# A change to a kernel

A Trainium2 kernel in raw Bass for eight cores. Each change is traced through the code before it is run; then its result is given, and at the end why.

## The inputs

From the reference program:

~~~python
D_MODEL = 1024
BATCH = 8
SEQ = 2048
DEPTH = 1
DEC_BATCH = 128
DEC_SEQ = 8
PAST_LEN = 16384
RET_HEADS = 4
RET_DK = 128
RET_DV = 128
RET_QK_W = RET_HEADS * RET_DK
RET_V_W = RET_HEADS * RET_DV
RET_CHUNK = 128
ROPE_BASE = 10000.0
SSM_W = D_MODEL // 2
SSM_GROUP = 16
SSM_GROUPS = SSM_W // SSM_GROUP
SSM_STATE = 64
DT_MIN = 1e-3
DT_MAX = 1e-1
D_FF = 4 * D_MODEL
N_BRANCH = 2
EPS = 1e-6
IN_SPLITS = (RET_QK_W, 2 * RET_QK_W, 2 * RET_QK_W + RET_V_W, 2 * RET_QK_W + 2 * RET_V_W,
             2 * RET_QK_W + 2 * RET_V_W + SSM_W, 2 * RET_QK_W + 2 * RET_V_W + SSM_W + D_MODEL)
IN_COLS = 2 * RET_QK_W + 2 * RET_V_W + SSM_W + N_BRANCH * D_MODEL
def setup_inputs(seed: int = 0) -> dict:
    key = jax.random.key(seed)
    ks = jax.random.split(key, 28)
    f32 = jnp.float32
    nrm = lambda k, shape, s: jax.random.normal(k, shape, f32) * s
    n_idx = jnp.arange(SSM_STATE, dtype=f32)
    lam_re = -0.5 + nrm(ks[10], (DEPTH, SSM_GROUPS, SSM_STATE), 0.01)
    lam_im = math.pi * n_idx[None, None, :] + nrm(ks[11], (DEPTH, SSM_GROUPS, SSM_STATE), 0.01)
    log_dt = jax.random.uniform(ks[12], (DEPTH, SSM_GROUPS), f32, math.log(DT_MIN), math.log(DT_MAX))
    return {
        'x_prompt': nrm(ks[0], (BATCH, SEQ, D_MODEL), 1.0),
        'x_sample': nrm(ks[1], (DEC_BATCH, DEC_SEQ, D_MODEL), 1.0),
        'c_prompt': nrm(ks[2], (BATCH, D_MODEL), 1.0),
        'c_sample': nrm(ks[3], (DEC_BATCH, D_MODEL), 1.0),
        'state_ret': nrm(ks[4], (DEPTH, DEC_BATCH, RET_HEADS, RET_DK, RET_DV), 1.0),
        'state_ssm_re': nrm(ks[5], (DEPTH, DEC_BATCH, SSM_GROUPS, SSM_STATE), 0.5),
        'state_ssm_im': nrm(ks[6], (DEPTH, DEC_BATCH, SSM_GROUPS, SSM_STATE), 0.5),
        'w_ada': nrm(ks[7], (DEPTH, D_MODEL, 6 * D_MODEL), D_MODEL ** -0.5),
        'b_ada': nrm(ks[8], (DEPTH, 6 * D_MODEL), 0.02),
        'norm1_g': 1.0 + nrm(ks[9], (DEPTH, D_MODEL), 0.02),
        'norm2_g': 1.0 + nrm(ks[13], (DEPTH, D_MODEL), 0.02),
        'w_in': nrm(ks[14], (DEPTH, D_MODEL, IN_COLS), D_MODEL ** -0.5),
        'ssm_lambda_re': lam_re,
        'ssm_lambda_im': lam_im,
        'ssm_log_dt': log_dt,
        'ssm_b_re': nrm(ks[15], (DEPTH, SSM_GROUPS, SSM_STATE, SSM_GROUP), (2 * SSM_GROUP) ** -0.5),
        'ssm_b_im': nrm(ks[16], (DEPTH, SSM_GROUPS, SSM_STATE, SSM_GROUP), (2 * SSM_GROUP) ** -0.5),
        'ssm_c_re': nrm(ks[17], (DEPTH, SSM_GROUPS, SSM_GROUP, SSM_STATE), (2 * SSM_STATE) ** -0.5),
        'ssm_c_im': nrm(ks[18], (DEPTH, SSM_GROUPS, SSM_GROUP, SSM_STATE), (2 * SSM_STATE) ** -0.5),
        'ssm_d': nrm(ks[19], (DEPTH, SSM_GROUPS, SSM_GROUP), 1.0),
        'w_glu': nrm(ks[20], (DEPTH, SSM_W, SSM_W), SSM_W ** -0.5),
        'w_br': nrm(ks[21], (DEPTH, RET_V_W, D_MODEL), RET_V_W ** -0.5),
        'w_bs': nrm(ks[22], (DEPTH, SSM_W, D_MODEL), SSM_W ** -0.5),
        'w_out': nrm(ks[23], (DEPTH, D_MODEL, D_MODEL), D_MODEL ** -0.5),
        'w_up': nrm(ks[24], (DEPTH, D_MODEL, D_FF), D_MODEL ** -0.5),
        'w_down': nrm(ks[25], (DEPTH, D_FF, D_MODEL), D_FF ** -0.5),
        'norm_f_g': 1.0 + nrm(ks[26], (D_MODEL,), 0.02),
    }
~~~

## The kernel

This version passes the check below. Parts that the changes do not touch are left out, as marked.

~~~python
import math
from contextlib import ExitStack
import numpy as np
import concourse.bass as bass
import concourse.mybir as mybir
from concourse.bass_utils import run_bass_kernel_spmd
F32 = mybir.dt.float32
BF16 = mybir.dt.bfloat16
I32 = mybir.dt.int32
AF = mybir.ActivationFunctionType
ALU = mybir.AluOpType
MUL, ADD, SUB = ALU.mult, ALU.add, ALU.subtract
D = 1024
# ... lines 14 to 17 left out
NT = 17
# ... lines 19 to 64 left out
    for T in range(NT):
# ... lines 66 to 93 left out
def build_program(cd):
# ... lines 95 to 127 left out
    hTd = dint("hTd", [NT, 128, D], BF16)
    retd = dint("retd", [NT, 128, 512], BF16)
    uTd_ = dint("uTd", [4, 32, 128, 64], BF16)
    uDd = dint("uDd", [32, 128, 16], BF16)
    ysd = dint("ysd", [4, 32, 128, 64], BF16)
# ... lines 133 to 138 left out
    with es:
# ... lines 140 to 206 left out
        yg = AR.alloc([2, 512], BF16)
# ... lines 208 to 215 left out
        hT2 = [AR.alloc([8, 128], BF16) for _ in range(2)]
# ... lines 217 to 227 left out
        retT2 = [AR.alloc([4, 128], BF16) for _ in range(2)]
# ... lines 229 to 273 left out
        htmp = yg.rearrange("p a b -> p (a b)").bitcast(F32)
# ... lines 275 to 345 left out
        n_hT = sem("n_hT")
        d_hTs = [sem("d_hTs%d" % i) for i in range(2)]
# ... lines 348 to 372 left out
        r_retT = sem("r_retT")
        d_rts = [sem("d_rts%d" % i) for i in range(2)]
# ... lines 375 to 392 left out
        s_gl = sem("s_gl")
        d_yw = sem("d_yw")
# ... lines 395 to 414 left out
        d_gt1 = sem("d_gt1")
# ... lines 416 to 457 left out
        def s_ended(it):
            return s_begun(it - 2)
# ... lines 460 to 468 left out
        def pe_program(e):
# ... lines 470 to 483 left out
            def front_1(T):
                if T == 0:
                    e.wait_ge(c_ident, 2)
                if T >= 1:
                    e.wait_ge(n_hT, T)
# ... lines 489 to 491 left out
            def qk_1(T):
                hT = hT2[T % 2]
                e.wait_ge(n_hT, T + 1)
                e.wait_ge(d_wQK, 16)
                for j in range(2):
# ... lines 497 to 500 left out
                    if s_begun(T - 1) is not None:
# ... lines 502 to 508 left out
            def vg_1(T):
                hT = hT2[T % 2]
                e.wait_ge(d_wVG, 16)
                for j in range(2):
# ... lines 513 to 520 left out
                    if s_ended(T - 1) is not None:
                        e.wait_ge(s_gl, 2 * s_ended(T - 1) + 1 + j)
# ... lines 523 to 527 left out
            def u_1(T):
                hT = hT2[T % 2]
# ... lines 530 to 560 left out
            def scores_1(T):
                e.wait_ge(r_qkT, T + 1)
                e.wait_ge(n_hT, min(T + 3, NT))
# ... lines 564 to 566 left out
            def ret_1(T):
# ... lines 568 to 577 left out
                if T != PD:
# ... lines 579 to 586 left out
                    if T >= 1:
                        e.wait_ge(r_retT, min(T, NT - 2))
# ... lines 589 to 602 left out
            def ret_dec():
                e.wait_ge(r_oTs, 1)
                e.wait_ge(r_retT, PD)
# ... lines 606 to 649 left out
            def state_S5(s, b):
                u, hf = s // 2, s % 2
                e.wait_ge(d_U8[hf], 16 * (u + 1))
                if s == 0:
                    e.wait_ge(t_wstc, 4)
                for part in range(2):
                    for gi in range(8):
                        gl = hf * 8 + gi
                        for gh in range(2):
                            hs = slice(64 * gh, 64 * gh + 64)
                            ins = e.matmul(bank(b + part)[hs, gi * 64:(gi + 1) * 64], lhsT=Wst[:, part, gl, hs], rhs=U8[hf][:, gh, gi, :], start=True, stop=True)
                    ins.then_inc(s_D, 1)
            def out_S5(s, b):
                hf = s % 2
# ... lines 664 to 667 left out
                for gi in range(8):
                    gl = hf * 8 + gi
                    o = [bank(b + gh)[:, gi * 64:(gi + 1) * 64] for gh in range(2)]
                    for gh, hs in H2:
                        e.matmul(o[gh], lhsT=Toep[:, gh * 16 + gl, :], rhs=U8[hf][:, gh, gi, :], start=True, stop=False)
# ... lines 673 to 710 left out
            for T in range(NT):
# ... lines 712 to 736 left out
                if s_begun(T) is not None:
# ... lines 738 to 740 left out
                if s_ended(T) is not None:
                    e.wait_ge(r_vb, T + 1)
                    e.wait_ge(r_gs, T + 1)
                    out_S5(s_ended(T), 2)
# ... lines 745 to 750 left out
            def gate_r(T):
                hT = hT2[(T + 1) % 2]
                e.wait_ge(d_hTl[(T + 1) % 2], 16 * (T // 2 + 1))
                e.wait_ge(d_wG, 32)
                for hh in range(2):
                    if T >= 1:
                        e.wait_ge(p_ms, 2 * (T - 1) + 1 + hh)
                    else:
                        e.wait_ge(r_rt, 2 * NT - 1 + hh)
                        if s_begun(16) is not None:
# ... lines 761 to 767 left out
            def gate_s(T):
                hT = hT2[(T + 1) % 2]
                for hh in range(2):
# ... lines 771 to 775 left out
                    if T >= 1 and s_begun(16 + T) is not None:
# ... lines 777 to 783 left out
            def front_2(T, b):
                if b == 4:
                    e.wait_ge(p_cr, 2 * (T + 1) + 2)
                    if s_ended(16 + T + 2) is not None:
                        e.wait_ge(s_gl, 2 * s_ended(16 + T + 2) + 1)
# ... lines 789 to 791 left out
            def out_2(T):
                if T >= 1:
                    e.wait_ge(p_ba, T)
                else:
                    e.wait_ge(r_retf, NT)
                    e.wait_ge(r_retT, NT - 1)
                e.wait_ge(p_mrg, 2 * T + 2)
                e.wait_ge(d_wout, 16)
                for hf in range(2):
                    for k in range(8):
                        ins = e.matmul(bank(6 + hf), lhsT=mrg2[T % 2][:, k, :], rhs=wout[:, k, hf * 512:(hf + 1) * 512], start=k == 0, stop=k == 7)
                ins.then_inc(p_out, 1)
            def branch_r(T):
                e.wait_ge(d_rtl[T % 2], 16 * (T // 2 + 1))
                e.wait_ge(d_wbr, 16)
                for hh in range(2):
                    if T >= 2 and hh == 0:
                        e.wait_ge(n_hT, NT + T - 1)
                    if hh == 1 and glu_of(17 + T)[0] is not None:
# ... lines 811 to 821 left out
                    if s_ended(16 + T) is not None:
                        e.wait_ge(s_gl, 2 * s_ended(16 + T) + 1 + hh)
                    if T == 1 and hh == 0:
                        e.wait_ge(r_retT, NT)
# ... lines 826 to 830 left out
            def branch_s(T):
                u, j = unit_of(T)
                e.wait_ge(d_wbs, 16)
                if u is None:
# ... lines 835 to 854 left out
            for T in range(NT):
# ... lines 856 to 860 left out
                if T == 1:
                    e.wait_ge(p_cr, 1)
                    if s_ended(17) is not None:
                        e.wait_ge(s_gl, 2 * s_ended(17) + 1)
# ... lines 865 to 867 left out
                if T >= 1 and (glu_of(it)[0] is not None or it == IT_GLUD):
                    e.wait_ge(p_cr, 2 * T)
                    if s_ended(it - 1) is not None:
                        e.wait_ge(s_gl, 2 * s_ended(it - 1) + 2)
# ... lines 872 to 883 left out
                if s_begun(it) is not None:
# ... lines 885 to 887 left out
                if s_ended(it) is not None:
                    e.wait_ge(p_cr, 2 * T + 2)
                    out_S5(s_ended(it), 4)
            out_2(16)
            front_2(15, 0)
            def up_F(T):
                e.wait_ge(d_h2[T % 2], 16 * (T // 2 + 1))
                for f4 in range(8):
# ... lines 896 to 904 left out
                    for fi in range(4):
                        f = f4 * 4 + fi
                        for k in range(8):
                            ins = e.matmul(bank(2 + i % 4)[:, fi * 128:(fi + 1) * 128], lhsT=wup[k][:, f * 128:(f + 1) * 128], rhs=hT2[T % 2][:, k, :], start=k == 0, stop=k == 7)
                    ins.then_inc(f_up, 1)
            F_ORDER = list(range(16, 32)) + list(range(16))
            def down_F(T):
                e.wait_ge(f_ga, T)
                e.wait_ge(f_hid, 8 * T + 8)
                for hf in range(2):
                    for i, f in enumerate(F_ORDER):
                        ins = e.matmul(bank(6 + hf), lhsT=hid2[T % 2][:, f, :], rhs=wdn(f)[:, hf * 512:(hf + 1) * 512], start=i == 0, stop=i == 31)
                ins.then_inc(f_dn, 1)
            def down_F01():
                e.wait_ge(p_ba, NT)
                e.wait_ge(n_hT, 2 * NT)
                e.wait_ge(f_hid, 16)
                for c in range(4):
                    e.wait_ge(d_wdn[c], 32 if c < 3 else 48)
                    for T in range(2):
                        for hf in range(2):
                            for i in range(c * 8, c * 8 + 8):
                                f = F_ORDER[i]
                                ins = e.matmul(bank((6 if T == 0 else 0) + hf), lhsT=hid2[T][:, f, :], rhs=wdn(f)[:, hf * 512:(hf + 1) * 512], start=i == 0, stop=i == 31)
# ... lines 929 to 951 left out
        def act_program(e):
# ... lines 953 to 970 left out
            def front_hT(n, b, scale_, shift_, dst):
                e.wait_ge(n_tp, n + 1)
                for k in range(8):
                    ins = e.activation(out=dst[:, k, :], in_=bankbf(b)[:, k * 128:(k + 1) * 128], func=AF.Identity, scale=scale_[:, k, 0:1], bias=shift_[:, k, 0:1])
                ins.then_inc(n_hT, 1)
            def hT_1(T):
                if T == 0:
                    e.wait_ge(m_A, 4)
                if T >= 2:
                    e.wait_ge(r_u, T - 1)
                    e.wait_ge(d_hTs[T % 2], 16 * (T // 2))
                front_hT(T, 5, A1, sh1, hT2[T % 2])
            def vb_1(T):
                e.wait_ge(r_z, 4 * T + 3)
                if T >= 2:
                    if T != PD:
                        e.wait_ge(r_bkv, prompts_before(T - 1))
                    if T == PD + 2:
                        e.wait_ge(r_oT, 1)
                e.copy(out=vbd if T == PD else vb2[T % 2], in_=bank(2)).then_inc(r_vb, 1)
            def tg_1(T):
                e.wait_ge(r_z, 4 * T + 4)
                if T >= 2:
                    e.wait_ge(r_retf, T - 1)
                e.activation(out=gs2[T % 2], in_=bank(3), func=AF.Tanh, scale=0.5).then_inc(r_tg, 1)
            def qkT_1(T):
                e.wait_ge(r_bt, T + 1)
                if T >= 1:
                    if T - 1 == PD:
                        e.wait_ge(r_oT, 1)
                    else:
                        e.wait_ge(r_bkv, prompts_before(T))
                e.copy(out=qkT.rearrange("p a b -> p (a b)"), in_=bankbf(4)).then_inc(r_qkT, 1)
            def retT_1(T, b):
                e.wait_ge(r_brt, T + 1)
                if T >= 2:
                    e.wait_ge(d_rts[T % 2], 16 * (T // 2))
                e.copy(out=retT2[T % 2].rearrange("p a b -> p (a b)"), in_=bankbf(b)[:, 0:512]).then_inc(r_retT, 1)
            def uT_1(T):
                u, j = unit_of(T)
                e.wait_ge(r_u, T + 1)
                src = bank(6).rearrange("p (c t n) -> p c t n", c=4, t=8)
                if u is None:
                    e.copy(out=uTd.rearrange("p c (t n) -> p c t n", t=8), in_=src).then_inc(r_uT, 1)
                else:
                    if j == 0 and u >= 1:
                        e.wait_ge(d_uw, 16 * u)
                    e.copy(out=uT.rearrange("p c (t n) -> p c t n", t=8)[:, :, :, j * 16:(j + 1) * 16], in_=src).then_inc(r_uT, 1)
            def squares_1(T):
                e.wait_ge(r_bo, T + 1)
                if T >= 1:
                    e.wait_ge(r_ms4, T)
                b = 4 if T == PD else 7
                if T >= 2:
                    e.wait_ge(d_rts[T % 2], 16 * (T // 2))
                for h in range(4):
                    ins = e.activation(out=retT2[T % 2][:, h, :], in_=bank(b)[:, h * 128:(h + 1) * 128], func=AF.Square, accum_out=stat[:, 8 + h:9 + h])
                ins.then_inc(r_ss, 1)
            def Rb_1(T):
                i = prompts_before(T)
                e.wait_ge(r_Rf, i + 1)
                if i >= 1:
                    e.wait_ge(r_bo, T + 1)
                e.copy(out=Rb, in_=Rf).then_inc(r_Rb, 1)
            def Dsb_S5(s, b):
                for part in range(2):
                    e.wait_ge(s_D, 2 * s + 1 + part)
                    if s >= 1:
                        e.wait_ge(s_Z, s)
                        e.wait_ge(s_Y, 2 * s)
                    e.copy(out=Dsb[:, part, :], in_=bank(b + part)).then_inc(s_Dc, 1)
            def gelu_S5(s, b):
                for gh in range(2):
                    e.wait_ge(s_y, 2 * s + 1 + gh)
                    if s >= 1:
                        e.wait_ge(d_yw, 16 * s)
                    e.activation(out=yg[:, gh, :], in_=bank(b + gh), func=AF.Gelu_apprx_tanh).then_inc(s_gl, 1)
            def tgl_2(i, b):
                e.wait_ge(p_glu, i + 1)
                if i >= 1:
                    e.wait_ge(p_ssmg, i)
                e.activation(out=tgl, in_=bank(b), func=AF.Tanh, scale=0.5).then_inc(p_tgl, 1)
            def front2_hT(T, b):
                if T >= 1:
                    e.wait_ge(d_h2s, 16 * T)
                else:
# ... lines 1057 to 1070 stand in the diff
                    tgl_2(T - 13, 7)
                vb_1(T)
                tg_1(T)
# ... lines 1074 to 1079 stand in the diff
                    e.wait_ge(r_oT, 1)
                    e.copy(out=oTs, in_=bank(7)).then_inc(r_oTs, 1)
                if T in (1, 2):
                    for gq in range(2):
                        i = 2 * (T - 1) + gq
                        e.wait_ge(t_wst, i + 1)
                        e.copy(out=Wst[:, T - 1, gq * 8:(gq + 1) * 8, :].rearrange("p g q -> p (g q)"), in_=bankbf(gq)).then_inc(t_wstc, 1)
                if 2 <= T <= 5:
                    for kq in (2 * T - 4, 2 * T - 3):
                        e.wait_ge(t_Kd, kq + 1)
                        src = bank(2 + kq % 2)[0:16, :].rearrange("p (g c) -> p g c", g=4)
                        e.copy(out=Kb[0:16, kq * 4:(kq + 1) * 4, 0:112], in_=src[:, :, 0:112]).then_inc(t_Ka, 1)
                if T == 4:
                    e.wait_ge(t_dve, N_CL)
                    e.wait_ge(t_pool, N_POOL)
                    e.wait_ge(t_wst, 4)
                    for part in range(2):
                        e.copy(out=CL[:, part].rearrange("p g (m l) -> p g m l", l=8), in_=Cl[:, part].rearrange("p g l m -> p g m l")).then_inc(t_CL, 1)
                if T == 7:
                    e.wait_ge(d_toep, 128)
                    for i in range(4):
                        g = slice(8 * i, 8 * i + 8)
                        e.copy(out=Toep[:, g, :].rearrange("p g (m l) -> p g m l", l=8), in_=Ttmp[:, g, :].rearrange("p g (l m) -> p g m l", l=8)).then_inc(t_Tp, 1)
                if s_begun(T) is not None:
# ... lines 1104 to 1109 stand in the diff
                    e.wait_ge(e_y, 1)
                    e.wait_ge(d_uDw, 16)
                    for gh in range(2):
                        e.activation(out=ygd[:, gh * 256:(gh + 1) * 256], in_=bank(2 + gh)[:, 0:256], func=AF.Gelu_apprx_tanh).then_inc(e_gl, 1)
                if T >= 1 and T - 1 != PD:
                    Rb_1(T - 1)
            def tr_2(T):
                for hh in range(2):
                    e.wait_ge(p_gr, 2 * T + 1 + hh)
                    if T >= 1:
                        e.wait_ge(p_cr, 2 * (T - 1) + 1 + hh)
                    elif hh == 0:
                        e.wait_ge(r_qr, 2 * NT)
                    e.activation(out=trb[:, hh * 4:(hh + 1) * 4, :].rearrange("p a b -> p (a b)"), in_=bank(hh), func=AF.Tanh, scale=0.5).then_inc(p_tr, 1)
            def ts_2(T):
                for hh in range(2):
                    e.wait_ge(p_gs, 2 * T + 1 + hh)
                    if T >= 1:
                        e.wait_ge(p_ms, 2 * (T - 1) + 1 + hh)
                    e.activation(out=tsb[:, hh * 4:(hh + 1) * 4, :].rearrange("p a b -> p (a b)"), in_=bank(2 + hh), func=AF.Tanh, scale=0.5).then_inc(p_ts, 1)
            def sq_2(T):
                n = NT + T
                e.wait_ge(p_x1, T + 1)
                e.wait_ge(n_ms, n - 1)
                e.activation(out=battn.bitcast(BF16)[:, 0:D], in_=x2[n % 2], func=AF.Square, accum_out=stat[:, n % 2:n % 2 + 1]).then_inc(n_sq, 1)
            for T in range(NT):
                it = NT + T
                tr_2(T)
                if T == 0:
                    qkT_1(16)
                    retT_1(15, 6)
                if T == 1:
                    retT_1(16, 4)
                if T >= 2:
                    front2_hT(T - 2, 4)
                if T >= 1:
                    if it == IT_GLUD:
                        tgl_2(8, 5)
                    elif glu_of(it)[0] is not None:
# ... lines 1149 to 1154 stand in the diff
                if s_begun(it) is not None:
# ... lines 1156 to 1161 stand in the diff
                for f4 in range(8):
                    i = 8 * T + f4
                    e.wait_ge(f_up, i + 1)
                    if i >= 2:
                        e.wait_ge(f_hid, i - 1)
                    else:
                        e.wait_ge(p_bs, 2 * NT)
                    e.activation(out=rl2[i % 2], in_=bank(2 + i % 4), func=AF.Relu).then_inc(f_rl, 1)
            def end_F(T):
                e.wait_ge(f_x2, T + 1)
                if T >= 1:
                    e.wait_ge(n_ms, 2 * NT + T)
                else:
                    e.wait_ge(p_mrg, 2 * NT)
                e.activation(out=hbB, in_=junkB, func=AF.Square, accum_out=stat[:, 24:25]).then_inc(n_sq, 1)
            up_F(0)
            front2_hT(16, 1)
            up_F(1)
            end_F(0)
            up_F(2)
            end_F(1)
            for T in range(2, NT):
                if T + 1 < NT:
                    up_F(T + 1)
                end_F(T)
        def dve_program(e):
            e.wait_ge(d_cT, 32)
            e.memset(nhalf, -0.5).then_inc(c_ident, 1)
            e.wait_ge(d_ident, 16)
            e.tensor_copy(out=identb, in_=ident).then_inc(c_ident, 1)
            steps = [0]
            def done(ins):
                ins.then_inc(t_dve, 1)
                steps[0] += 1
                e.wait_ge(t_dve, steps[0])
            def tt_(o, a, b, op):
                done(e.tensor_tensor(out=o, in0=a, in1=b, op=op))
            def ts_(o, a, s1, s2, o0, o1=None):
                if o1 is None:
                    done(e.tensor_scalar(out=o, in0=a, scalar1=s1, scalar2=None, op0=o0))
                else:
                    done(e.tensor_scalar(out=o, in0=a, scalar1=s1, scalar2=s2, op0=o0, op1=o1))
            def stt_(o, a, s, b, o0, o1):
                done(e.scalar_tensor_tensor(out=o, in0=a, scalar=s, in1=b, op0=o0, op1=o1))
            def angle(dst, src, shift):
                ts_(tA[5], src, shift, None, ADD)
                ts_(tI, tA[5], 1.0 / TWO_PI, None, MUL)
                done(e.tensor_copy(out=tA[6], in_=tI))
                stt_(dst, tA[6], -TWO_PI, tA[5], MUL, ADD)
                ts_(dst, dst, 3.1415925, -3.1415925, ALU.min, ALU.max)
            def powers():
                e.wait_ge(d_s5p, 48)
                e.wait_ge(t_exp, 1)
                tt_(tA[1], lamr, tA[0], MUL)
                tt_(tA[2], lami, tA[0], MUL)
                assert steps[0] == N_LDT, steps
                angle(tA[7], tA[2], 0.0)
                angle(tA[12], tA[2], math.pi / 2.0)
                assert steps[0] == N_ANG, steps
                e.wait_ge(t_exp, 6)
                tt_(PW[:, 0, 1, :], tA[3], tA[9], MUL)
                tt_(PW[:, 1, 1, :], tA[3], tA[8], MUL)
                done(e.memset(PW[:, 0, 0, :], 1.0))
                done(e.memset(PW[:, 1, 0, :], 0.0))
                for l0, n in ((1, 1), (2, 2), (4, 4)):
                    a = [PW[:, c, 1:1 + n, :] for c in range(2)]
                    b = [PW[:, c, l0, :].unsqueeze(1).to_broadcast([128, n, 16]) for c in range(2)]
                    o = [PW[:, c, l0 + 1:l0 + 1 + n, :] for c in range(2)]
                    t = [x[:, 0:16 * n].rearrange("p (l g) -> p l g", l=n) for x in tB]
                    tt_(t[0], a[0], b[0], MUL)
                    tt_(t[1], a[1], b[1], MUL)
                    tt_(t[2], a[0], b[1], MUL)
                    tt_(t[3], a[1], b[0], MUL)
                    tt_(o[0], t[0], t[1], SUB)
                    tt_(o[1], t[2], t[3], ADD)
                assert steps[0] == N_PW, steps
                for l in range(8):
                    done(e.tensor_copy(out=PWr[:, :, l, :], in_=PW[:, :, 8 - l, :]))
            def input_factor():
# ... lines 1241 to 1266 left out
            def prods(hf, tab, wr, wi):
                g = slice(8 * hf, 8 * hf + 8)
# ... lines 1269 to 1272 left out
            def state_weights(hf):
                p, w, t = prods(hf, PW, EB[:, 0], EB[:, 1])
                o = [Wall[:, c, 8 * hf:8 * hf + 8, :].rearrange("p g (m l) -> p g l m", l=8) for c in range(2)]
# ... lines 1276 to 1281 left out
            def out_weights(hf):
                p, w, t = prods(hf, PWr, Cr, Ci)
                o = [Cl[:, c, 8 * hf:8 * hf + 8].rearrange("p g l m -> p (g l m)") for c in range(2)]
# ... lines 1285 to 1303 left out
            def mod_B(j):
# ... lines 1305 to 1313 left out
                else:
# ... lines 1315 to 1318 left out
                    dst = (sh2 if j < 6 else A2)[:, k:k + 4, :]
                    e.tensor_tensor(out=dst, in0=ps, in1=b, op=ADD).then_inc(m_evB, 1)
                    if j >= 6:
                        e.wait_ge(m_evB, j + 1)
                        g = cols[:, 56 + k:60 + k].unsqueeze(2).to_broadcast([128, 4, 17])
                        e.scalar_tensor_tensor(out=dst, in0=dst, scalar=1.0, in1=g, op0=ADD, op1=MUL).then_inc(m_A2, 1)
# ... lines 1325 to 1334 left out
            def hT_dec(n, b, tmp, scale_, shift_, dst, seen):
                e.wait_ge(n_tp, n + 1)
                for i in range(2):
# ... lines 1338 to 1345 left out
                    d4 = dst[:, 4 * i:4 * i + 4, :].rearrange("p k (t r) -> p k t r", t=8)
                    e.tensor_tensor(out=d4, in0=t4, in1=sh, op=ADD).then_inc(n_hT if i == 1 else n_tmp, 1)
# ... lines 1348 to 1394 left out
            def glv(t, hf):
                return t[:, 8 * hf:8 * hf + 8, :].rearrange("p g n -> p (g n)")
            def rot_S5(s, b):
                hf = s % 2
                for part in range(2):
# ... lines 1400 to 1404 left out
                    e.tensor_tensor(out=H[:, part, :], in0=bank(b + part), in1=glv(cosT, hf), op=MUL).then_inc(s_a, 1)
            def scan_S5(s, first):
                u, hf = s // 2, s % 2
                H4 = H.rearrange("p c (g n) -> p c g n", g=8)
                if first:
# ... lines 1410 to 1413 left out
                    if u >= 1:
                        g = slice(8 * hf, 8 * hf + 8)
# ... lines 1416 to 1432 left out
                e.tensor_tensor_scan(out=Dsb[:, part, :], data0=glv(rpow, hf), data1=H[:, part, :], initial=0.0, op0=MUL, op1=ADD).then_inc(s_Q, 1)
            def unrot_S5(s):
                hf = s % 2
                e.wait_ge(s_Q, 2 * s + 2)
                e.tensor_tensor(out=H, in0=Dsb, in1=glv(cosT, hf).unsqueeze(1).to_broadcast([128, 2, 512]), op=MUL).then_inc(s_Z, 1)
            def state_S5(s):
                u, hf = s // 2, s % 2
                g = slice(8 * hf, 8 * hf + 8)
# ... lines 1441 to 1474 left out
            def gate_glu(i, raw, dst):
                e.wait_ge(p_tgl, i + 1)
                e.scalar_tensor_tensor(out=dst, in0=tgl, scalar=1.0, in1=raw, op0=ADD, op1=MUL).then_inc(p_ssmg, 1)
# ... lines 1478 to 1487 left out
            for T in range(NT):
                if T + 1 == PD:
                    e.wait_ge(r_u, PD - 1)
                    e.wait_ge(d_hTs[PD % 2], 16 * (PD // 2))
                    e.wait_ge(t_CL, 2)
                    hT_dec(PD, 5, htmp, A1, sh1, hT2[PD % 2], 0)
# ... lines 1494 to 1497 left out
                if s_ended(T) is not None:
                    state_S5(s_ended(T))
                if s_begun(T - 1) is not None:
# ... lines 1501 to 1521 left out
                if s_begun(T - 1) is not None:
# ... lines 1523 to 1538 left out
                if s_begun(T) is not None:
                    rot_S5(s_begun(T), 0)
                if s_begun(T - 1) is not None:
# ... lines 1542 to 1559 left out
            def ms_2(T):
                for hh in range(2):
# ... lines 1562 to 1573 left out
                    if T == 1:
                        e.wait_ge(d_rts[0], 16 * 9)
                    e.tensor_tensor(out=mrg2[T % 2][:, hh * 4:(hh + 1) * 4, :], in0=msf[hh], in1=cr[:, hh * 4:(hh + 1) * 4, :], op=ADD).then_inc(p_mrg, 1)
            for T in range(NT):
# ... lines 1578 to 1583 left out
                if s_ended(it) is not None:
                    state_S5(s_ended(it))
                if s_begun(it - 1) is not None:
# ... lines 1587 to 1589 left out
                elif T >= 1 and glu_of(it)[0] is not None:
# ... lines 1591 to 1596 left out
                if s_begun(it - 1) is not None:
# ... lines 1598 to 1604 left out
                if s_begun(it) is not None:
# ... lines 1606 to 1609 left out
                if s_begun(it - 1) is not None:
# ... lines 1611 to 1675 left out
        def pool_program(e):
# ... lines 1677 to 1734 left out
            def rot_1(T):
                for j in range(2):
                    dst = qr2[T % 2] if j == 0 else krd if T == PD else kr2[T % 2]
# ... lines 1738 to 1742 left out
                    e.tensor_tensor(out=dst, in0=rt0[j], in1=rt1, op=ADD).then_inc(r_qr, 1)
# ... lines 1744 to 1748 left out
            def glv(t, hf):
                return t[:, 8 * hf:8 * hf + 8, :].rearrange("p g n -> p (g n)")
# ... lines 1751 to 1761 left out
            for T in range(NT):
# ... lines 1763 to 1786 left out
                if T == 16:
                    e.wait_ge(r_z, 4 * 16 + 2)
                    cast_load(e, wbr, w_br, d_wbr)
                    cast_load(e, wbs, w_bs, d_wbs)
                    e.wait_ge(r_z, 4 * 16 + 4)
                    cast_load(e, wout, w_out, d_wout)
                if T >= 1:
                    rs4_1(T - 1)
                if s_begun(T - 1) is not None:
                    unsin_S5(s_begun(T - 1))
                if s_begun(T) is not None:
                    sin_S5(s_begun(T))
            def x1_2(T):
                n = NT + T
                e.wait_ge(p_ba, T + 1)
                e.wait_ge(d_x[n % 2], 16 * (n // 2 + 1))
                e.tensor_tensor(out=x2[n % 2], in0=battn, in1=x2[n % 2], op=ADD).then_inc(p_x1, 1)
            def load_wup(k):
                e.dma_start(out=wup[k], in_=w_up[k * 128:(k + 1) * 128, :], max_dma_last_dim=4096).then_inc(d_wup, 16)
            for T in range(NT):
                it = NT + T
                if T == 0:
                    rs4_1(16)
                if s_begun(it - 1) is not None:
                    unsin_S5(s_begun(it - 1))
                if T >= 1:
                    x1_2(T - 1)
                if s_begun(it) is not None:
                    sin_S5(s_begun(it))
                if T >= 1:
                    front_rs(NT + T - 1)
                if T == 1:
                    e.wait_ge(r_u, NT)
                    load_wup(0)
                if it == 25:
                    e.wait_ge(s_gl, 16)
                    e.wait_ge(d_yw, 128)
                    e.wait_ge(d_uw, 64)
                    e.wait_ge(d_yDw, 16)
                    for k in range(1, 8):
                        load_wup(k)
            e.wait_ge(p_gs, 2 * NT)
            for i in range(2):
                cast_load(e, wdnH[:, i * 8:(i + 1) * 8, :], w_down[2048 + i * 1024:2048 + (i + 1) * 1024, :], d_wdn[i])
            x1_2(16)
            front_rs(NT + 16)
            cast_load(e, wdnL[:, 0:8, :], w_down[0:1024, :], d_wdn[2])
            cast_load(e, wdnL[:, 8:16, :], w_down[1024:2048, :], d_wdn[3])
            for T in range(NT):
                e.wait_ge(n_ms, 2 * NT + T + 1)
                if T >= 1:
                    e.wait_ge(f_yo, T)
                e.tensor_tensor(out=stat[:, 26:27], in0=stat[:, 25:26], in1=nhalf[:, 0:1], op=ALU.pow).then_inc(n_rs, 1)
        def sp_program(e):
            e.dma_start(out=cTf, in_=cT_in).then_inc(d_cT, 16)
            e.dma_start(out=cols, in_=cols_in).then_inc(d_cT, 16)
            e.dma_start(out=s5c, in_=s5p).then_inc(d_s5p, 16)
            e.dma_start(out=ident, in_=k_ident).then_inc(d_ident, 16)
            e.dma_start(out=dI[0:16], in_=dskip).then_inc(d_s5p, 16)
            e.dma_start(out=seqp, in_=k_seqp).then_inc(d_s5p, 16)
            def load_x(n):
                T = n % NT
                if n >= 2:
                    e.wait_ge(n_xn, n - 1)
                if n >= NT + 2:
                    e.wait_ge(d_x1s, 16 * (T - 1))
                e.dma_start(out=x2[n % 2], in_=xin[T]).then_inc(d_x[n % 2], 16)
            def load_rot(T):
                if T >= 2:
                    e.wait_ge(r_rt, 2 * (T - 1))
                e.dma_start(out=rot2[T % 2].rearrange("p a h d -> p (a h d)"), in_=k_rot[T]).then_inc(d_rot[T % 2], 16)
            def load_mask(i):
                e.dma_start(out=mask.rearrange("p h i -> p (h i)"), in_=k_mask[i]).then_inc(d_mask, 16)
            load_x(0)
            load_x(1)
            load_rot(0)
            load_mask(0)
            load_x(2)
            load_rot(1)
# ... lines 1866 to 1877 stand in the diff
            def load_U8(s):
                u, hf = s // 2, s % 2
                e.wait_ge(d_uw, 16 * (u + 1))
                if u >= 1:
                    e.wait_ge(s_y, 2 * (s - 2) + 2)
                else:
                    e.wait_ge(d_kd, 32)
                    e.wait_ge(t_CL, 2)
# ... lines 1886 to 1896 stand in the diff
                    e.wait_ge(p_ssmg, n_glu(u - 1, 3) + 1)
                    e.wait_ge(p_glu, n_glu(u - 1, 3) + 1)
                src = ysd[u].rearrange("(c g) q n -> (c g q n)", c=4).rearrange("(c p x) -> p c x", c=4, p=128)
                e.dma_start(out=ssm, in_=src).then_inc(d_ssm, 16)
            def tables():
                e.wait_ge(t_Kd, 8)
                e.wait_ge(t_Ka, 8)
                e.dma_start(out=kdd[:, :, 0:128], in_=Kb[0:16]).then_inc(d_kd, 16)
                e.wait_ge(t_tz, 1)
                zero = Toep[0:16].rearrange("p g c -> p (g c)")[:, 0:32 * 112].rearrange("p (g c) -> p g c", g=32)
                e.dma_start(out=kdd[:, :, 128:240], in_=zero).then_inc(d_kd, 16)
                e.wait_ge(d_kd, 32)
                e.wait_ge(t_CL, 2)
                e.wait_ge(t_pool, N_POOL)
                for a in range(8):
                    e.dma_start(out=Ttmp[a:128:8], in_=kdd[:, :, (7 - a) * 16:(7 - a) * 16 + 128]).then_inc(d_toep, 16)
            def decode_u():
                e.wait_ge(r_uT, PD + 1)
                e.dma_start(out=uDd.rearrange("g q n -> (g q n)").rearrange("(c p x) -> p c x", c=4, p=128), in_=uTd).then_inc(d_uDw, 16)
                e.wait_ge(d_uDw, 16)
                e.dma_start(out=U8d, in_=uDd.rearrange("g p n -> p g n")).then_inc(d_U8d, 16)
            def store_gt(j):
                if j < 2:
                    e.wait_ge(m_A2, j + 1)
                else:
                    e.wait_ge(m_evB, j + 1)
                e.dma_start(out=gtd[j // 2][:, (j % 2) * 512:(j % 2) * 512 + 512], in_=gts[j % 2][0:17]).then_inc(d_gts[j % 2], 16)
            def load_hT(T):
                n = NT + T
                if T < 2:
                    e.wait_ge(r_u, n - 1)
                else:
                    e.wait_ge(p_gs, 2 * (T - 1))
                e.wait_ge(d_hTs[T % 2], 16 * (T // 2 + 1))
                e.wait_ge(d_hTs[n % 2], 16 * ((NT - 1 - n % 2) // 2 + 1))
                e.dma_start(out=hT2[n % 2].rearrange("p a b -> p (a b)"), in_=hTd[T]).then_inc(d_hTl[n % 2], 16)
            def load_ret(T):
                e.wait_ge(d_rts[T % 2], 16 * (T // 2 + 1))
                if T >= 2:
                    e.wait_ge(p_br, 2 * (T - 1))
                else:
                    e.wait_ge(r_rt, 2 * NT - 2)
                e.dma_start(out=rtl[T % 2].rearrange("p a b -> p (a b)"), in_=retd[T]).then_inc(d_rtl[T % 2], 16)
            def store_x1(T):
                n = NT + T
                e.wait_ge(p_x1, T + 1)
                e.dma_start(out=x1d[T], in_=x2[n % 2]).then_inc(d_x1s, 16)
# ... lines 1944 to 1959 stand in the diff
                    tables()
                for s, t in ((0, 5), (1, 6), (2, 9), (3, 11), (4, 14), (5, 16)):
                    if T == t:
                        load_U8(s)
                if T == PD:
                    e.wait_ge(t_Tp, 4)
                    e.dma_start(out=SD.rearrange("p c g b -> p (c g b)"), in_=sssm).then_inc(d_SD, 16)
                if T == PD + 1:
                    decode_u()
                if T == PD:
                    e.wait_ge(r_Pm, PD)
                    load_mask(1)
                if T == PD + 1:
                    e.wait_ge(r_Pm, PD + 1)
                    load_mask(0)
                if T == 16:
                    load_hT(0)
                    load_ret(0)
                    load_ret(1)
                if T == 11:
                    load_ssm(0)
                    e.wait_ge(e_st, 5)
                    e.dma_start(out=o_ssd, in_=sd0.rearrange("p c g b -> p (c g b)")).then_inc(d_ssd, 16)
# ... lines 1983 to 1990 stand in the diff
            def load_gt(which, row, dst, s_):
                if row == 0:
                    e.dma_start(out=dst, in_=gtd[which, 0:1, :].partition_broadcast(128)).then_inc(s_, 16)
                else:
                    for t in range(8):
                        e.dma_start(out=dst[t * 16:(t + 1) * 16], in_=gtd[which, 1:17, :]).then_inc(s_, 16)
            load_hT(1)
            e.wait_ge(r_rt, 2 * NT)
            e.wait_ge(d_gts[0], 32)
            e.wait_ge(d_gts[1], 32)
            load_gt(0, 0, gtP, d_gt1)
            for T in range(NT):
                it = NT + T
                if T >= 1 and T + 1 < NT:
# ... lines 2005 to 2021 stand in the diff
                if T >= 2:
                    store_h2(T - 2)
                if it == 21:
                    load_U8(7)
                if it == 22:
                    load_ssm(2)
                if it == 26:
# ... lines 2029 to 2036 stand in the diff
                if T >= 1 and T + 1 < NT:
                    load_x(NT + T + 1)
            def load_h2(T):
                if T < 2:
                    e.wait_ge(p_gs, 2 * (16 + T))
                    e.wait_ge(d_h2s, 16 * 2)
                else:
                    e.wait_ge(f_up, 8 * (T - 1))
                    e.wait_ge(d_h2s, 16 * (T + 1))
                e.dma_start(out=hT2[T % 2].rearrange("p a b -> p (a b)"), in_=h2d[T]).then_inc(d_h2[T % 2], 16)
            def load_x1(T):
                if T < 2:
                    e.wait_ge(n_xn, 2 * NT - 1 + T)
                    e.wait_ge(d_x1s, 16 * NT)
                elif T == 2:
                    e.wait_ge(p_ba, NT)
                else:
                    e.wait_ge(f_x2, T - 2)
                e.dma_start(out=x13[T % 3], in_=x1d[T]).then_inc(d_x1[T % 3], 16)
            def load_R0f(b_):
                if b_ < 2:
                    e.wait_ge(p_glu, 17)
                else:
                    e.wait_ge(g_Rn, b_ - 1)
                e.dma_start(out=R0f[b_ % 2], in_=sret[b_].rearrange("h d e -> d h e")).then_inc(d_R0f[b_ % 2], 16)
            def store_Rn(b_):
                e.wait_ge(g_Rn, b_ + 1)
                e.dma_start(out=o_rets[b_].rearrange("h d e -> d h e"), in_=Rn2[b_ % 2]).then_inc(d_Rn[b_ % 2], 16)
            load_h2(0)
            load_h2(1)
            store_h2(15)
            store_x1(16)
            load_R0f(0)
            load_R0f(1)
            for T in range(3):
                load_x1(T)
            store_h2(16)
            e.wait_ge(p_br, 2 * NT)
            e.wait_ge(d_h2s, 16 * NT)
            load_gt(1, 0, gt2P, d_gt2)
            e.wait_ge(p_mrg, 2 * NT)
            e.wait_ge(p_out, NT)
            load_gt(1, 1, gt2D, d_gt2)
            e.dma_start(out=gfb, in_=nfg.partition_broadcast(128)).then_inc(d_gt2, 16)
            for T in range(NT):
                if T + 2 < NT:
                    load_h2(T + 2)
                if T >= 1:
                    store_Rn(T - 1)
                    if T + 1 < 16:
                        load_R0f(T + 1)
                e.wait_ge(f_yo, T + 1)
                e.dma_start(out=yout[T], in_=yo).then_inc(d_y, 16)
                if T + 3 < NT:
                    load_x1(T + 3)
            e.wait_ge(d_y, 16 * NT)
            e.wait_ge(d_retp, 16)
            e.wait_ge(d_ssp, 16)
            e.wait_ge(d_ssd, 16)
            for i in range(2):
                e.wait_ge(d_Rn[i], 128)
        with nc.Block() as block:
            block.tensor(pe_program)
            block.scalar(act_program)
            block.vector(dve_program)
            block.gpsimd(pool_program)
            block.sync(sp_program)
    return nc
_CACHE = {}
def gl_rows(a):
    a = a.reshape((2, 16, 64) + a.shape[2:])
    a = np.moveaxis(a, 2, 1)
    return np.ascontiguousarray(a.reshape((128, 16) + a.shape[3:]))
def make_in_maps(inputs):
    consts, cd = host_consts()
    tok = tile_order()
    f = lambda a: np.ascontiguousarray(np.asarray(a, dtype=np.float32))
    xp = f(inputs['x_prompt'])
    xsm = f(inputs['x_sample'])
# ... lines 2116 to 2186 left out
~~~

## The check

Each version is built for the chip and then run in the instruction-level simulator with its race detector on. The run must end, and the outputs must be finite and agree with the reference within bounds. A version can fail by a data race, a semaphore race, a deadlock, NaN or inf, wrong values, a read of memory that it has not written, or a refusal by the build. The simulator fills memory that was never written with NaN and refuses most reads of bytes that still belong to an earlier tile.

## Change 1, to the kernel above

~~~diff
--- before.py
+++ after.py
@@ -1057,14 +1057,28 @@
                     e.wait_ge(m_A2, 4)
                 if T != PD:
                     front_hT(NT + T, b, A2, sh2, h2T)
+            def store_hT(T):
+                e.wait_ge(n_hT, T + 1)
+                e.dma_start(out=hTd[T], in_=hT2[T % 2].rearrange("p a b -> p (a b)")).then_inc(d_hTs[T % 2], 16)
+            def store_ret(T):
+                e.wait_ge(r_retT, T + 1)
+                e.dma_start(out=retd[T], in_=retT2[T % 2].rearrange("p a b -> p (a b)")).then_inc(d_rts[T % 2], 16)
+            def store_yg(s):
+                u, hf = s // 2, s % 2
+                e.wait_ge(s_gl, 2 * s + 2)
+                dst = ysd[u].rearrange("(q g) p n -> q p g n", q=2)
+                e.dma_start(out=dst[hf], in_=yg.rearrange("p h (g n) -> p (h g) n", g=8)).then_inc(d_yw, 16)
             front_sq(0)
             front_sq(1)
             hT_1(0)
+            store_hT(0)
             for T in range(NT):
                 if T + 1 < NT and T + 1 != PD:
                     hT_1(T + 1)
                 if T >= 1:
                     qkT_1(T - 1)
+                if T + 1 < NT:
+                    store_hT(T + 1)
                 if T + 2 < NT:
                     front_sq(T + 2)
                 if 13 <= T <= 16:
@@ -1074,6 +1088,8 @@
                 if T >= 2:
                     retT_1(T - 2, 4)
                 uT_1(T)
+                if T >= 2:
+                    store_ret(T - 2)
                 if T >= 1 and T - 1 != PD:
                     squares_1(T - 1)
                 if T == PD + 1:
@@ -1104,6 +1120,7 @@
                     Dsb_S5(s_begun(T), 0)
                 if s_ended(T) is not None:
                     gelu_S5(s_ended(T), 2)
+                    store_yg(s_ended(T))
                 if T == PD + 1:
                     squares_1(PD)
                 if T == PD + 4:
@@ -1149,6 +1166,10 @@
                         tgl_2(n_glu(*glu_of(it)), 5)
                 ts_2(T)
                 if T == 0:
+                    store_ret(15)
+                if T == 1:
+                    store_ret(16)
+                if T == 0:
                     squares_1(16)
                 if T >= 1:
                     sq_2(T - 1)
@@ -1156,6 +1177,7 @@
                     Dsb_S5(s_begun(it), 2)
                 if s_ended(it) is not None:
                     gelu_S5(s_ended(it), 4)
+                    store_yg(s_ended(it))
             front2_hT(15, 0)
             sq_2(16)
             def up_F(T):
@@ -1866,12 +1888,6 @@
             e.wait_ge(m_mmA, 4)
             for j, c0 in enumerate((2048, 2560, 5120, 5632)):
                 e.dma_start(out=gtb[j][0:17], in_=b_row[:, c0:c0 + 512].partition_broadcast(17)).then_inc(d_gtb, 16)
-            def store_hT(T):
-                e.wait_ge(n_hT, T + 1)
-                e.dma_start(out=hTd[T], in_=hT2[T % 2].rearrange("p a b -> p (a b)")).then_inc(d_hTs[T % 2], 16)
-            def store_ret(T):
-                e.wait_ge(r_retT, T + 1)
-                e.dma_start(out=retd[T], in_=retT2[T % 2].rearrange("p a b -> p (a b)")).then_inc(d_rts[T % 2], 16)
             def store_uT(u):
                 e.wait_ge(r_uT, (4, 8, 13, 17)[u])
                 e.dma_start(out=uTd_[u].rearrange("(c g) q n -> (c g q n)", c=4).rearrange("(c p x) -> p c x", c=4, p=128), in_=uT).then_inc(d_uw, 16)
@@ -1886,11 +1902,6 @@
                     e.wait_ge(t_pool, N_POOL)
                 src = uTd_[u].rearrange("(q g) p n -> q p g n", q=2)
                 e.dma_start(out=U8[hf].rearrange("p h g n -> p (h g) n"), in_=src[hf]).then_inc(d_U8[hf], 16)
-            def store_yg(s):
-                u, hf = s // 2, s % 2
-                e.wait_ge(s_gl, 2 * s + 2)
-                dst = ysd[u].rearrange("(q g) p n -> q p g n", q=2)
-                e.dma_start(out=dst[hf], in_=yg.rearrange("p h (g n) -> p (h g) n", g=8)).then_inc(d_yw, 16)
             def load_ssm(u):
                 e.wait_ge(d_yw, 32 * (u + 1))
                 if u >= 1:
@@ -1944,16 +1955,11 @@
             def store_h2(T):
                 e.wait_ge(n_hT, NT + T + 1)
                 e.dma_start(out=h2d[T], in_=h2T.rearrange("p a b -> p (a b)")).then_inc(d_h2s, 16)
-            store_hT(0)
             for T in range(NT):
                 if T + 3 < NT + 2:
                     load_x(T + 3)
-                if T + 1 < NT:
-                    store_hT(T + 1)
                 if T + 2 < NT:
                     load_rot(T + 2)
-                if T >= 2:
-                    store_ret(T - 2)
                 if 1 <= T <= 4:
                     store_gt(T - 1)
                 if T == 5:
@@ -1983,8 +1989,6 @@
                 for u, t in ((0, 3), (1, 7), (2, 12), (3, 16)):
                     if T == t:
                         store_uT(u)
-                if s_ended(T) is not None:
-                    store_yg(s_ended(T))
                 if T == PD + 4:
                     e.wait_ge(e_gl, 2)
                     e.dma_start(out=yDd.rearrange("g p n -> p g n"), in_=ygd.rearrange("p (g n) -> p g n", g=32)).then_inc(d_yDw, 16)
@@ -2005,17 +2009,16 @@
                     load_hT(T + 1)
                     load_ret(T + 1)
                 if it == 17:
-                    store_ret(15)
                     load_ssm(1)
                 if it == 19:
                     load_U8(6)
                 if it == 18:
-                    store_ret(16)
                     e.wait_ge(r_Rf, NT - 1)
                     e.dma_start(out=o_retp.rearrange("h d e -> d h e"), in_=Rf).then_inc(d_retp, 16)
                     e.wait_ge(d_retp, 16)
                     e.wait_ge(r_bo, NT)
                     e.wait_ge(d_rts[1], 16 * 8)
+                    e.wait_ge(d_rts[0], 16 * 9)
                     load_gt(0, 1, gtD, d_gt1)
                     e.wait_ge(d_yDw, 16)
                     e.dma_start(out=ssmd, in_=yDd.rearrange("g q n -> (g q n)").rearrange("(c p x) -> p c x", c=4, p=128)).then_inc(d_ssmd, 16)
@@ -2029,8 +2032,6 @@
                     load_ssm(3)
                 if T >= 1:
                     store_x1(T - 1)
-                if s_ended(it) is not None:
-                    store_yg(s_ended(it))
                 if it == 24:
                     e.wait_ge(s_f, 40)
                     e.dma_start(out=o_ssp, in_=SL.rearrange("p c g -> p (c g)")).then_inc(d_ssp, 16)
~~~

### Trace

1. The diff in order.
   - ACT gains `store_hT`, `store_ret` and `store_yg`: SBUF reads of `hT2`, `retT2` and `yg`, DRAM writes of `hTd`, `retd` and `ysd`, and semaphores `d_hTs`, `d_rts` and `d_yw`.
   - ACT calls `store_hT(0)` before its loop and `store_hT(T + 1)` after `qkT_1(T - 1)`.
   - ACT calls `store_ret(T - 2)` after `uT_1(T)`, and `store_yg` after each `gelu_S5`.
   - In the second loop `store_ret(15)` and `store_ret(16)` follow `ts_2(0)` and `ts_2(1)`.
   - SP loses the same definitions and calls, and their waits on `n_hT`, `r_retT` and `s_gl`.
   - SP gains `e.wait_ge(d_rts[0], 16 * 9)` at it == 18.

2. Legality. The source and destination of each store are bf16, so nothing is cast. The Trainium skill's DMA page lets SP and ACT issue hardware-generated DMAs, and reserves casts and accumulation for GpSimd. The access patterns are unchanged, and `store_yg` uses about 16 runs on each of 128 partitions, far below the descriptor limit.

3. Could a store read its source before ACT has finished writing it? Issue order alone would not protect it. Each store waits on completion: `n_hT` T+1, `r_retT` T+1, `s_gl` 2s+2. For s = 0 the two gelus raise `s_gl` to 2, and for s = 7 to 16. Closed by these waits.

4. Could a buffer be overwritten during a store? `hT_1(2)` waits `d_hTs[0]` 16, `hT_1(16)` waits 128. `retT_1(T)` and `squares_1(T)` wait `16 * (T // 2)`: for T = 16, 128, the eight stores of tiles 0 to 14 of even parity. `gelu_S5(s)` waits `d_yw` 16s. Each of these stores is issued earlier in ACT's order: `squares_1(T - 1)` needs store T-3, issued one trip before. No self-deadlock.

5. Do two stores share one semaphore while both are in flight? The waits of step 4 sit between them. The exception is tile PD, which DVE writes. The unit counts (4, 8, 13, 17) and the SP times fit PD = 8. `hT_dec` waits `d_hTs[0]` 64, then raises `n_hT` to 9, and `store_hT(8)` waits for that 9. The order carries through DVE.

6. Does ACT now deadlock at T = 7, where `store_hT(8)` waits on DVE? DVE needs `r_u` 7, `d_hTs[0]` 64, `t_CL` 2 and `n_tp` 9. The `t_CL` copies are at ACT T = 4, store 6 at T = 5. `front_sq(8)` is at T = 6. `r_u` 7 comes from `u_1(6)`, whose result ACT consumed at T = 6. PE's `scores_1(6)` already demands `n_hT` 9 and `r_qkT` 7, and `qkT_1(6)` stands before the new store. The Toeplitz copies at ACT T = 7 come after it, but `hT_dec` does not wait on them. The remaining DVE and PE lines of that trip are left out; no printed wait closes a cycle.

7. `htmp` is `yg` under another view. Can `hT_dec(8)` meet a store of `yg`? `load_ssm(0)` at SP T = 11 formerly needed store 1 issued by SP T = 10, and the first gelu follows t_Tp work. ACT cannot now pass `store_hT(8)` in T = 7 until `hT_dec` has ended, so gelus from T = 7 on come after it. The exact `s_begun` table is left out.

8. Second loop. `store_ret(15)` comes after `ts_2(0)`, which needs `p_gs` 2; `store_ret(16)` after `ts_2(1)`, which needs `p_gs` 4 and `p_ms` 2. The waiters are DVE's `ms_2(1)` and SP at it == 18, both on `d_rts[0]` 144. `p_ms` 2 belongs to `ms_2(0)`, before the DVE wait. For `gate_s(1)`, `load_hT(1)` stands before SP's loop, and `load_ssm(1)` is issued at it 17. What SP issues after its wait in that trip (`gtD`, `ssmd`, `store_x1(0)`, `load_x(19)`) does not feed `ts_2(1)` in any printed line. Nine even tiles, 0 to 16, give 144, so the count is reachable.

9. What order did SP lose? `store_ret(16)` held it until `r_retT` 17 before `gtD`; the new wait on 144 implies that. `load_hT` waits on both `d_hTs`: `load_hT(0)` fills `hT2[1]` and waits `d_hTs[1]` 128, store 15 included; `load_hT(1)` waits `d_hTs[0]` 144. `load_ret` waits on `d_rts`, `load_ssm` on `d_yw` 32(u+1). `load_U8`, `load_rot` and `load_x` carry their own waits, and the `SD` load and the later `load_mask` calls stand behind waits of their own. For `gtP`, `r_rt` 34 and both `d_gts` remain; its allocation is left out. Pool's `load_wup` still waits `s_gl` 16 and `d_yw` 128.

10. Weighing. No fault was followed to failure. The riskiest access is the `gtD` load, whose lost order is restored by `d_rts[0]` 144; next is ACT's stall on tile 8, for which no printed wait closes a cycle. An unseen overlay that leaned on SP's old order stays possible, as a data race. The forecast is a pass.

Verdict before the run: it passes the check (chance of passing: 80 in 100).

### Result

The version passed the check. It also gave the right result on a Trainium2 chip.

## Why change 1 passed

A near version failed with a data race:

~~~text
RaceCondition: Single-core race (core 0)
WRITE(arena) without proper synchronization with prior op WRITE(arena) which is DVE instruction #516, but this WRITE is only synchronized with DVE instructions through #512. The current op is SDMA packets on HWDGE queue of SP (qSPDynamicHW) engines 0,1,2,3,4,5,6,7,8,9,10,11,12,13,14,15 (#88 on engine 0).
[cut]
~~~

From that version to this one:

~~~diff
--- before.py
+++ after.py
@@ -2019,4 +2019,5 @@
                     e.wait_ge(r_bo, NT)
                     e.wait_ge(d_rts[1], 16 * 8)
+                    e.wait_ge(d_rts[0], 16 * 9)
                     load_gt(0, 1, gtD, d_gt1)
                     e.wait_ge(d_yDw, 16)
~~~

The place that could most easily have broken is the `gtD` load on SP at `it == 18`. Before the change SP itself ran `store_ret(16)` there, and its `e.wait_ge(r_retT, T + 1)` held SP until count 17. The change moves that store to ACT, so SP loses the wait. What keeps the order is the added `e.wait_ge(d_rts[0], 16 * 9)`: the ninth even-tile store is `store_ret(16)`, which ACT issues only after `r_retT` 17, and its full count means that the store has landed.

The near version differs by that line alone. Its message names an SP DMA write into the arena ordered with DVE only through #512, while an earlier DVE write is #516. The current op is likely the first DMA of `load_gt(0, 1, gtD, d_gt1)`, the load next after the missing line; the DVE instruction is not named and the allocation of `gtD` is left out. So SP's knowledge of that DVE write came through ACT's `retT_1(16, 4)` and the store; the lines that tie DVE to `retT_1(16, 4)` are left out. The rule comes from the code and the message: a moved DMA takes its waits with it, and later DMAs on the old queue lose the order they carried.

The trace in hindsight. Steps 9 and 10 decided it: they list the order that SP lost and close the `gtD` load with 144 on `d_rts[0]`, which step 8 counts as the nine stores of the even tiles 0 to 16. Step 8's list of waiters is incomplete: `load_ret(16)` later waits on `d_rts[0]` 144 as well. Step 9 speaks of `r_retT` 17; the near version's message shows that DVE writes, too, were ordered through the lost wait, which the trace did not spell out. The result settles, for the simulator, the stall of step 6 and the view shared by `htmp` and `yg` in step 7. Steps 6 and 7 rested on left-out PE and DVE lines and the left-out `s_begun` table, step 9 on the left-out allocation of `gtP`. The chip run gave right values.

To carry over. When a DMA and its wait move to another queue, list every later DMA on the old queue that reuses memory, and find for each a remaining wait that still covers the earlier writers and readers, the moved DMA included.
